# A change to a kernel

A Trainium2 kernel in raw Bass. Each change is traced through the code before it is run; then its result is given, and at the end why.

## The inputs

From the reference program:

~~~python
D_MODEL = 1024
BATCH = 1
SEQ = 128
DEPTH = 1
DEC_BATCH = 1
DEC_SEQ = 512
PAST_LEN = 128
GRID_W = 64
N_HEADS = 8
KV_HEADS = 2
HEAD_DIM = 128
Q_GROUP = N_HEADS // KV_HEADS
ATTN_WIDTH = N_HEADS * HEAD_DIM
KV_WIDTH = KV_HEADS * HEAD_DIM
WINDOW = 128
BLOCK = 128
ROPE_BASE = 10000.0
ROPE_AXIS_FREQS = HEAD_DIM // 4
LRU_WIDTH = 1024
LRU_BLOCKS = 8
LRU_BLOCK_W = LRU_WIDTH // LRU_BLOCKS
LRU_C = 8.0
CONV_W = 4
CONV_PAD_LEFT = 2
PEER_HEADS = 8
N_KEYS = 128
N_EXPERTS = N_KEYS * N_KEYS
PK_DIM = 256
PK_HALF = PK_DIM // 2
PEER_TOPK = 16
PEER_CHUNK = 128
NORM_EPS = 1e-6
NEG_INF = -1e30
IN_COLS = ATTN_WIDTH + 2 * KV_WIDTH + 2 * LRU_WIDTH + 2 * D_MODEL
IN_SPLITS = (ATTN_WIDTH,
             ATTN_WIDTH + KV_WIDTH,
             ATTN_WIDTH + 2 * KV_WIDTH,
             ATTN_WIDTH + 2 * KV_WIDTH + LRU_WIDTH,
             ATTN_WIDTH + 2 * KV_WIDTH + 2 * LRU_WIDTH,
             ATTN_WIDTH + 2 * KV_WIDTH + 2 * LRU_WIDTH + D_MODEL)
~~~

The reference program's inputs, by name, type and shape:

~~~text
x_prompt: float32 [1, 128, 1024]
x_sample: float32 [1, 512, 1024]
c: float32 [1, 1024]
cache_k: float32 [1, 1, 128, 2, 128]
cache_v: float32 [1, 1, 128, 2, 128]
state_h_fwd: float32 [1, 1, 1024]
state_h_bwd: float32 [1, 1, 1024]
c_ctx: float32 [1024]
norm_attn_g: float32 [1, 1024]
norm_ffn_g: float32 [1, 1024]
final_g: float32 [1024]
w_ada: float32 [1, 1024, 6144]
b_ada: float32 [1, 6144]
w_in: float32 [1, 1024, 5632]
attn_sink: float32 [1, 8]
conv_w: float32 [1, 4, 1024]
conv_b: float32 [1, 1024]
lru_w_a: float32 [1, 2, 8, 128, 128]
lru_b_a: float32 [1, 2, 1024]
lru_w_i: float32 [1, 2, 8, 128, 128]
lru_b_i: float32 [1, 2, 1024]
lru_lambda: float32 [1, 2, 1024]
w_attn_o: float32 [1, 1024, 1024]
w_rnn_o: float32 [1, 1024, 1024]
w_out: float32 [1, 1024, 1024]
peer_w_q: float32 [1, 1024, 2048]
peer_keys: float32 [1, 8, 2, 128, 128]
peer_u: float32 [1, 16384, 1024]
peer_v: float32 [1, 16384, 1024]
~~~

## The kernel

This version passes the check below. Parts that the changes do not touch are left out, as marked.

~~~python
from contextlib import ExitStack
import concourse.bass as bass
from concourse import mybir
ALU = mybir.AluOpType
ACT = mybir.ActivationFunctionType
AX_X = mybir.AxisListType.X
F32 = mybir.dt.float32
U32 = mybir.dt.uint32
P = 128
GELU_C = 0.044715
GELU_S = 0.7978845608028654
NEG_BIG = -3.0e38
class Chain:
    def __init__(self, eng, sem):
        self.eng, self.sem, self.n = eng, sem, 0
    def mark(self, ins):
        self.n += 1
        ins.then_inc(self.sem, 1)
        return self.n
    def wait(self, n=None):
        self.eng.wait_ge(self.sem, self.n if n is None else n)
# ... lines 22 to 24 left out
def hybrid_step(nc, ins, outs, ada_scratch):
    y_prompt, y_sample, new_k, new_v, new_hf, new_hb = outs
    D = ins["w_in"].shape[1]
    KD = D // P
    HD = ins["cache_k"].shape[-1]
    NKV = ins["cache_k"].shape[-2]
    NH = ins["attn_sink"].shape[-1]
    G = NH // NKV
    KVW = NKV * HD
    LB = ins["lru_w_a"].shape[2]
    HP = ins["peer_keys"].shape[1] * 2
    PH = HP // 2
    NKEY = ins["peer_keys"].shape[3]
    TOPK = 16
    SLOTS = PH * TOPK
    EPS = 1e-6
    SCALE = float(HD) ** -0.5
    TC = 256
# ... lines 43 to 48 left out
    TOK = [ins["x_prompt"].shape[1], ins["x_sample"].shape[1]]
    NT = [n // P for n in TOK]
    CH0 = [0, NT[0]]
    NCH = sum(NT)
    PHASES = (0, 1)
    CTX = TOK[1]
    bank, use, order = {}, {}, []
    bank_uses = [0] * 8
    def unit(key, b):
        bank[key] = b
        bank_uses[b] += 1
        use[key] = bank_uses[b]
        order.append(key)
# ... lines 62 to 80 left out
    for ph in PHASES:
# ... lines 82 to 86 left out
        def output_units(a, o):
            for m in range(KD):
                unit((ph, o, m), 4 + m % 4)
                if m + AHEAD < KD:
                    unit((ph, a, m + AHEAD), m % AHEAD)
        for j in range(LB):
            unit((ph, "xr", j), 2 * (j % 2))
# ... lines 94 to 100 stand in the diff
                gates(j - 1)
# ... lines 102 to 107 stand in the diff
            unit((ph, "kt"), 1)
        for h in range(NH):
            unit((ph, "q", h), 4 + h % G)
        qs = quads(ph)
        for h in range(G):
            unit((ph, "s", qs[0], h), h)
        for i, q in enumerate(qs):
# ... lines 115 to 150 left out
    WR = 4
    tiles, last_unit = [], {}
    def tile(key, unit_key):
        tiles.append(key)
        last_unit[key] = unit_key
    tile(("keys",), ("keys", HP // 4 - 1))
    for n in ada_first:
        tile(("ada", n), ("ada", n))
    for ph in PHASES:
# ... lines 160 to 165 stand in the diff
                    tile((ph, a, m + AHEAD), (ph, a, m + AHEAD + 1))
        for j in range(0, LB, 2):
            tile((ph, "xr", j), (ph, "xr", j + 1))
            tile((ph, "xg", j), (ph, "xg", j + 1))
            if ph == 0:
                for n in ada_lru[j:j + 2]:
# ... lines 172 to 178 stand in the diff
            tile((ph, "v"), (ph, "kv"))
        for h in range(0, NH, 2):
            tile((ph, "q", h), (ph, "q", h + 1))
        output_tiles("ga", "ao")
        for n in range(D // TC):
            tile((ph, "out", n), (ph, "mix", n, NT[ph] - 1))
        for i in range(0, HP, 2):
            tile((ph, "pq", i), (ph, "pq", i + 1))
# ... lines 187 to 194 stand in the diff
        if key[0] == "ada":
            w, c = ins["w_ada"][0], key[1] * TC
        else:
            ph, what, i = (*key, 0)[:3]
            w_in = ins["w_in"][0]
            w, c = {
                "xr": (w_in, C_XR + i * P), "xg": (w_in, C_XG + i * P),
                "gr": (w_in, C_GR + i * P), "ga": (w_in, C_GA + i * P),
                "k": (w_in, C_K), "v": (w_in, C_V), "q": (w_in, C_Q + i * P),
                "ro": (ins["w_rnn_o"][0], i * P), "ao": (ins["w_attn_o"][0], i * P),
                "out": (ins["w_out"][0], i * TC), "pq": (ins["peer_w_q"][0], i * P),
            }[what]
        return w.rearrange("(k p) n -> p k n", p=P)[:, :, c:c + TC]
    RING = 18
# ... lines 209 to 219 stand in the diff
        by.append("tensor" if table == "v" and (c < NCH - 1 or k % 2 == 0) else "vector")
        taken[by[-1]] += 1
        count_after.append(taken[by[-1]])
    slot_of = [n % EARLY_SLOTS for n in range(EARLY)]
    slot_of += [(EARLY_SLOTS + n) % RING for n in range(len(turns) - EARLY)]
    held_before, fills, landings = [], [0] * RING, []
    holder = [None] * RING
    for n, r in enumerate(slot_of):
        held_before.append(holder[r])
        holder[r] = n
# ... lines 230 to 236 stand in the diff
            return ctx.enter_context(nc.sbuf_tensor(name, shape, dt))
        def sem(name):
            return ctx.enter_context(nc.semaphore(name))
        N1 = TOK[1]
        TILE = KD * TC
        big = sb("big", [P, WR * TILE + 2 * KD * N1])
        w_tile = [big[:, s * TILE:(s + 1) * TILE].rearrange("p (k n) -> p k n", k=KD) for s in range(WR)]
        keys_tile = big[:, slot[("keys",)] * TILE:(slot[("keys",)] + 1) * TILE].rearrange("p (i d) -> p i d", i=HP)
        o_h = WR * TILE
        hT = big[:, o_h:o_h + KD * N1].rearrange("p (k n) -> p k n", k=KD)
# ... lines 247 to 252 left out
        acc = [mix_region[:, (2 + i) * D:(3 + i) * D] for i in range(2)]
# ... lines 254 to 268 left out
        cut = wk(2)[:, 0:P]
# ... lines 270 to 283 left out
        v_sb = attn[:, at_v:at_cos].rearrange("p (t n) -> p t n", n=KVW)
# ... lines 285 to 294 left out
        gf_row = sb("gf_row", [P, 2, D])
# ... lines 296 to 310 left out
        best = sb("best", [P, 3, SLOTS])
        pos = sb("pos", [P, 3, SLOTS], U32)
        sel = sb("sel", [P, 4, SLOTS])
        it_f = sb("it_f", [P, HP, TOPK])
        sred = sb("sred", [P, 2, PH])
        dots = sb("dots", [P, SLOTS])
# ... lines 317 to 322 stand in the diff
        ring += [big[:, i * D:(i + 1) * D] for i in range(WR * TILE // D)]
        ring += [big[:, o_h + KD * N1 + i * D:o_h + KD * N1 + (i + 1) * D] for i in range(KD * N1 // D)]
        assert len(ring) == RING
        late2 = mix_region[:, 2 * D:4 * D].rearrange("p (h n) -> p h n", h=HP)
        late34 = big[:, o_h:o_h + KD * N1].rearrange("p (t h n) -> p t h n", t=2, h=HP)
        psum = [ctx.enter_context(nc.psum_tensor(f"bank{b}", [P, 512], F32)) for b in range(8)]
# ... lines 329 to 331 left out
        bank_free = [sem(f"bank_free{b}") for b in range(8)]
        tile_full = [sem(f"tile_full{s}") for s in range(WR)]
# ... lines 334 to 355 left out
        row0_in = [sem(f"row0_in{r}") for r in range(RING0)]
        slot0_used, sums0_done = sem("slot0_used"), sem("sums0_done")
        row_used = {"vector": sem("vector_row_used"), "tensor": sem("tensor_row_used")}
# ... lines 359 to 361 left out
        sums_full, sums_free = sem("sums_full"), sem("sums_free")
# ... lines 363 to 373 left out
        def values_done(eng, Q, h):
            if h >= 2:
                eng.wait_ge(o_part, (G - 1) * Q + h - 1)
            elif Q:
                eng.wait_ge(bank_full[bank[o_units[Q - 1]]], use[o_units[Q - 1]])
        @block.sync
        def _(sp_):
# ... lines 381 to 388 left out
                (V_CB, ins["conv_b"].rearrange("o (r x) -> (o r) x", x=P)),
                (V_SF, ins["state_h_fwd"].rearrange("b o (r x) -> (b o r) x", x=P)),
                (V_SF + KD, ins["state_h_bwd"].rearrange("b o (r x) -> (b o r) x", x=P)),
            ):
# ... lines 393 to 401 stand in the diff
            load_tile(("keys",))
            sp_.dma_start(cos_sb[:, :], ins["rope_cos"]).then_inc(consts_in, 16)
            sp_.dma_start(sin_sb[:, :], ins["rope_sin"]).then_inc(consts_in, 16)
            sp_.dma_start(mask[:, :, :], ins["mask"].rearrange("p (i n) -> p i n", n=P)).then_inc(consts_in, 16)
# ... lines 406 to 408 left out
            sp_.dma_start(v_sb[:, NT[1], :], ins["cache_v"][0, 0].rearrange("s h d -> s (h d)")).then_inc(kctx_in, 16)
# ... lines 410 to 412 left out
            sp_.dma_start(ada_late[5], ins["b_ada"][0:1, 5 * D:6 * D].partition_broadcast(2)).then_inc(bada_in, 16)
            sp_.dma_start(x_all[:, 0:NT[0], :], ins["x_prompt"][0].rearrange("(t p) d -> p t d", p=P)).then_inc(x_in, 16)
            sp_.dma_start(x_all[:, NT[0]:NCH, :], ins["x_sample"][0].rearrange("(t p) d -> p t d", p=P)).then_inc(x_in, 16)
# ... lines 416 to 424 left out
            sp_.dma_start(ada_scratch[:, 0:2 * D], ada_sb[:, 0:2 * D]).then_inc(ada_saved, 16)
            sp_.wait_ge(ada_saved, 16)
            for ci in range(2):
                sp_.dma_start(mod_rows[2 * KD * ci:2 * KD * (ci + 1), :],
                              ada_scratch[ci, 0:2 * D].rearrange("(r x) -> r x", x=P)).then_inc(mod_in, 16)
            load_tile((0, "xr", 0))
            sp_.wait_ge(ada_ready, len(ada_first))
            sp_.dma_start(ada_scratch[:, 4 * D:5 * D], ada_sb[:, 4 * D:5 * D]).then_inc(ada_saved, 16)
            sp_.wait_ge(ada_saved, 32)
            for ph in PHASES:
                lo = tiles.index((0, "xr", 0)) + 1 if ph == 0 else tiles.index((1, "xr", 0))
                hi = tiles.index((1, "xr", 0)) if ph == 0 else len(tiles)
                for key in tiles[lo:hi]:
                    if key == (1, "xr", 4):
# ... lines 439 to 441 left out
                        sp_.dma_start(ada_scratch[:, 5 * D:6 * D], h2_all[0:2, C1, :]).then_inc(ada_saved, 16)
                        sp_.wait_ge(ada_saved, 64)
                        sp_.dma_start(gf_row[:, 0, :], ada_scratch[0, 5 * D:6 * D].partition_broadcast(P)).then_inc(final_in, 16)
                    if key == (0, "ro", 2):
                        sp_.wait_ge(ada_ready, len(ada_first) + len(ada_lru))
                        sp_.dma_start(ada_scratch[:, 2 * D:4 * D].rearrange("p (c n) -> p c n", c=2), ada_late[2])\
                            .then_inc(ada_saved, 16)
                    if key == (ph, "out", 0):
                        sp_.wait_ge(attn_ready, NKV * sum(NT[:ph + 1]))
                        if ph == 0:
                            sp_.wait_ge(ada_saved, 48)
                        for row, c in ((gate_row, 2), (scale_row, 4), (shift_row, 3)):
                            sp_.dma_start(row, ada_scratch[ph, c * D:(c + 1) * D].partition_broadcast(P)).then_inc(rows_in, 16)
                        sp_.dma_start(ffn_row, ins["norm_ffn_g"][0].partition_broadcast(P)).then_inc(rows_in, 16)
                    load_tile(key)
                    if key == (0, "ga", 0):
                        sp_.wait_ge(v_ready, 2)
                        sp_.dma_start(new_k[0, 0].rearrange("s h d -> s (h d)"), ktok[:, :]).then_inc(saved, 16)
                        sp_.dma_start(new_v[0, 0].rearrange("s h d -> s (h d)"), v_sb[:, 0, :]).then_inc(saved, 16)
                        sp_.wait_ge(saved, 32)
            sp_.wait_ge(sums0_done, 1)
            sp_.dma_start(gf_row[:, 1, :], ada_scratch[1, 5 * D:6 * D].partition_broadcast(P)).then_inc(final_in, 16)
            sp_.dma_start(final_row[:, :], ins["final_g"].partition_broadcast(P)).then_inc(final_in, 16)
            sp_.wait_ge(state_turned, 1)
            sp_.dma_start(new_hf[0, 0].rearrange("(r x) -> r x", x=P), state_out[0:LB, :]).then_inc(saved, 16)
            sp_.dma_start(new_hb[0, 0].rearrange("(r x) -> r x", x=P), state_out[LB:2 * LB, :]).then_inc(saved, 16)
# ... lines 468 to 471 left out
            sp_.wait_ge(saved, 16 * (4 + NCH))
        @block.tensor
        def _(pe):
            todo = list(order)
            stage = [0]
            def open_unit(key):
                assert todo.pop(0) == key, key
                if use[key] > 1:
                    pe.wait_ge(bank_free[bank[key]], use[key] - 1)
                return ps(key)
            def close_unit(key, last):
                last.then_inc(bank_full[bank[key]], 1)
            def arrived(key):
                pe.wait_ge(tile_full[slot[key]], 16 * fill[key])
                return w_tile[slot[key]]
# ... lines 487 to 500 left out
            for i in range(HP // 4):
                u = open_unit(("keys", i))
                for k in range(4):
                    last = nc.tensor.transpose(u[:, k * P:(k + 1) * P], keys_tile[:, 4 * i + k, :], ident[:, :])
# ... lines 505 to 507 left out
            for kv in range(NKV):
                last = nc.tensor.transpose(u[:, kv * P:(kv + 1) * P], ktok[:, kv * P:(kv + 1) * P], ident[:, :])
# ... lines 510 to 512 left out
            def adaln(n):
                w = arrived(("ada", n))
                u = open_unit(("ada", n))
                for k in range(KD):
                    last = nc.tensor.matmul(u[0:2, 0:TC], cond[:, k, :], w[:, k, :], start=(k == 0), stop=(k == KD - 1))
# ... lines 518 to 524 left out
            for ph in PHASES:
                N = TOK[ph]
                def feature_unit(key, w, col, src, n=N):
                    u = open_unit(key)
                    for k in range(KD):
                        last = nc.tensor.matmul(u[:, 0:n], w[:, k, col:col + P], src[:, k, 0:n],
                                                start=(k == 0), stop=(k == KD - 1))
                    close_unit(key, last)
                def norm1(ph):
                    for t in range(NT[ph]):
                        pe.wait_ge(xn_ready, var1(ph, t) + 1)
                        for i in range(2):
                            u = open_unit((ph, "xt", t, i))
                            for k in range(4):
                                last = nc.tensor.transpose(u[:, k * P:(k + 1) * P],
# ... lines 540 to 544 left out
                def gates(j):
                    if j == 0:
                        pe.wait_ge(lru_in, 64 * (ph + 1))
                    pe.wait_ge(xc_ready, LB * ph + j + 1)
                    for g in range(4):
                        d, w = g // 2, g % 2
                        u = open_unit((ph, "gate", j, g))
                        close_unit((ph, "gate", j, g), nc.tensor.matmul(
                            u[:, 0:N], lru_w[:, 2 * w + d, j, :], xc[j % 2][:, 0:N], start=True, stop=True))
                for j in range(LB):
                    wr, wg = arrived((ph, "xr", j - j % 2)), arrived((ph, "xg", j - j % 2))
                    feature_unit((ph, "xr", j), wr, (j % 2) * P, hT)
                    feature_unit((ph, "xg", j), wg, (j % 2) * P, hT)
# ... lines 558 to 571 stand in the diff
                        gates(j - 1)
                gates(LB - 1)
                stage_left()
                def merge_gate(a, m):
                    feature_unit((ph, a, m), arrived((ph, a, m - m % 2)), (m % 2) * P, hT)
                def outputs(a, o):
                    for m in range(KD):
                        feature_unit((ph, o, m), arrived((ph, o, m - m % 2)), (m % 2) * P, featT)
                        if m + AHEAD < KD:
# ... lines 581 to 586 stand in the diff
                    wk_, wv_ = arrived((ph, "k")), arrived((ph, "v"))
                    u = open_unit((ph, "kv"))
                    for w, o in ((wk_, 0), (wv_, KVW)):
                        for k in range(KD):
                            last = nc.tensor.matmul(u[:, o:o + KVW], hT[:, k, 0:P], w[:, k, :],
                                                    start=(k == 0), stop=(k == KD - 1))
                    close_unit((ph, "kv"), last)
                    pe.wait_ge(v_ready, 2)
                    u = open_unit((ph, "kt"))
                    for kv in range(NKV):
                        last = nc.tensor.transpose(u[:, kv * P:(kv + 1) * P], ktok[:, kv * P:(kv + 1) * P], ident[:, :])
# ... lines 598 to 605 left out
                def score_units(q):
# ... lines 607 to 609 left out
                    for h in range(G):
# ... lines 611 to 613 left out
                        last = nc.tensor.matmul(u[:, 0:win], qh, kT[:, kv, lo * P:lo * P + win], start=True, stop=True)
                        if ph:
                            last = nc.tensor.matmul(u[:, win:win + P], qh, kT[:, kv, CTX:CTX + P], start=True, stop=True)
                        close_unit(key, last)
                def turn_values(i):
                    q = qs[i]
                    Q = NKV * CH0[ph] + i
                    pe.wait_ge(o_ready, Q + 1)
                    u = open_unit((ph, "ot", q))
                    for h in range(G):
                        last = nc.tensor.transpose(u[:, h * P:(h + 1) * P], o_sb[Q % 2][:, h * P:(h + 1) * P], ident[:, :])
# ... lines 625 to 627 left out
                for i, q in enumerate(qs):
                    n, kv = q
                    Q = NKV * CH0[ph] + i
# ... lines 631 to 637 left out
                    def values(h):
                        pe.wait_ge(pT_ready[h % 2], G // 2 * Q + h // 2 + 1)
                        for i_, b in enumerate(blocks):
                            last = nc.tensor.matmul(o[:, h * P:(h + 1) * P], pT[h % 2][:, i_ * P:(i_ + 1) * P],
# ... lines 642 to 645 left out
                        else:
                            last.then_inc(o_part, 1)
                    for h in range(G):
# ... lines 649 to 651 left out
                        for i_ in range(len(blocks)):
                            last = nc.tensor.transpose(u[:, i_ * P:(i_ + 1) * P],
# ... lines 654 to 665 left out
                pe.wait_ge(attn_ready, NKV * sum(NT[:ph + 1]))
# ... lines 667 to 669 left out
                def turn_h2(t):
                    pe.wait_ge(xn_ready, var2(ph, t) + 1)
                    for i in range(2):
                        u = open_unit((ph, "h2", t, i))
                        for k in range(4):
                            f = (4 * i + k) * P
                            last = nc.tensor.transpose(u[:, k * P:(k + 1) * P], h2_all[:, CH0[ph] + t, f:f + P], ident[:, :])
                        close_unit((ph, "h2", t, i), last)
                for t in range(NT[ph]):
                    for n in range(D // TC):
# ... lines 680 to 682 left out
                        for k in range(KD):
                            last = nc.tensor.matmul(u[:, 0:TC], mixT[:, k, t * P:(t + 1) * P], w[:, k, :],
# ... lines 685 to 692 left out
                def scores(hp):
                    pe.wait_ge(pq_ready, HP * ph + hp + 1)
                    u = open_unit((ph, "sc", hp))
                    for t in range(NT[ph]):
                        last = nc.tensor.matmul(u[:, t * P:(t + 1) * P], pq_sb[hp % 2][:, t * P:(t + 1) * P],
# ... lines 698 to 709 left out
                if ph == 0:
                    pe.wait_ge(state_ready, 2 * LB)
                    u = open_unit(("state",))
                    close_unit(("state",), nc.tensor.transpose(u[0:2 * LB, 0:P], state[:, :], ident[:, :]))
                end_stage()
            for turn, (table, c, k) in enumerate(turns):
# ... lines 716 to 728 stand in the diff
        @block.scalar
        def _(act):
            chain = Chain(act, act_chain)
            stage = [0]
            def full(key):
                act.wait_ge(bank_full[bank[key]], use[key])
                return ps(key)
# ... lines 736 to 740 left out
            def run(out, in_, func, **kw):
                return nc.scalar.activation(out, in_, func, **kw)
# ... lines 743 to 745 left out
            run(silu_t[:, :], vcols[:, 0:2 * KD], ACT.Tanh, scale=0.5).then_inc(silu_half, 1)
            act.wait_ge(lam_abs, 1)
            run(sp[:, 1, :], sp[:, 0, :], ACT.Exp, scale=-1.0).then_inc(lam_exp, 1)
# ... lines 749 to 751 left out
            act.drain().then_inc(bank_free[bank[("kctx",)]], 1)
            act.drain().then_inc(bank_free[bank[("vcols",)]], 1)
            end_stage()
            def soft(c):
                act.wait_ge(bestdiff, c + 1)
                run(best[:, 1, :], best[:, 1, :], ACT.Exp).then_inc(soft_ready, 1)
            def gelu_dots(c):
                act.wait_ge(dots_ready, c + 1)
                run(gel[:, :], dots[:, :], ACT.Square).then_inc(gsq_ready, 1)
                act.wait_ge(gcub_ready, c + 1)
                run(gel[:, :], gel[:, :], ACT.Tanh, scale=GELU_C * GELU_S).then_inc(gt_ready, 1)
            def final(c):
                act.wait_ge(fvar_ready, c + 1)
                run(nrm[:, 2 * NCH + c, 2:3], nrm[:, 2 * NCH + c, 1:2], ACT.Sqrt).then_inc(fstd_ready, 1)
            for ph in PHASES:
                N = TOK[ph]
                def norm1(ph):
                    for t in range(NT[ph]):
                        v = var1(ph, t)
                        act.wait_ge(var_ready, v + 1)
                        run(nrm[:, v, 2:3], nrm[:, v, 1:2], ACT.Sqrt).then_inc(std_ready, 1)
                    for t in range(NT[ph]):
                        for i in range(2):
                            u = full((ph, "xt", t, i))
                            for k in range(4):
                                f = 4 * i + k
                                last = run(hT[:, f, t * P:(t + 1) * P], u[:, k * P:(k + 1) * P], ACT.Identity,
                                           scale=mod_a[:, ph, f:f + 1], bias=mod_b[:, ph, f:f + 1])
                            last.then_inc(bank_free[bank[(ph, "xt", t, i)]], 1)
# ... lines 781 to 783 left out
                def gelu_in(j):
                    u = full((ph, "xg", j))
                    run(featT[:, j, 0:N], u[:, 0:N], ACT.Square).then_inc(sq_ready, 1)
                    act.wait_ge(cub_ready, LB * ph + j + 1)
                    run(featT[:, j, 0:N], featT[:, j, 0:N], ACT.Tanh, scale=GELU_C * GELU_S).then_inc(gtanh_ready, 1)
                gelu_in(0)
                for j in range(LB):
# ... lines 791 to 801 stand in the diff
                        u = full((ph, "gate", j, 2 * d))
                        run(lt[d][:, 0:N], u[:, 0:N], ACT.Tanh, scale=0.5,
                            bias=half_b[:, d * LB + j:d * LB + j + 1]).then_inc(bank_free[bank[(ph, "gate", j, 2 * d)]], 1)
                        u = full((ph, "gate", j, 2 * d + 1))
                        run(lti[d][:, 0:N], u[:, 0:N], ACT.Tanh, scale=0.5,
                            bias=half_b[:, (2 + d) * LB + j:(2 + d) * LB + j + 1])\
                            .then_inc(bank_free[bank[(ph, "gate", j, 2 * d + 1)]], 1)
                    for d in range(2):
                        i = d * LB + j
                        act.wait_ge(bank_free[bank[(ph, "gate", j, 2 * d + 1)]], use[(ph, "gate", j, 2 * d + 1)])
                        chain.mark(run(lth[d][:, 0:N], lt[d][:, 0:N], ACT.Tanh, scale=sp[:, 7, i:i + 1], bias=sp[:, 7, i:i + 1]))
                        chain.mark(run(la[d][:, 0:N], lt[d][:, 0:N], ACT.Exp, scale=sp[:, 5, i:i + 1], bias=sp[:, 5, i:i + 1]))
                        run(le[d][:, 0:N], lt[d][:, 0:N], ACT.Exp, scale=sp[:, 6, i:i + 1], bias=sp[:, 6, i:i + 1])\
                            .then_inc(e2_ready, 1)
                    for d in range(2):
# ... lines 817 to 822 stand in the diff
                        if m >= 2:
                            act.wait_ge(mix_ready, i - 1)
                        u = full((ph, a, m))
                        chain.link(run(wk(2 + m % 2)[:, 0:N], u[:, 0:N], ACT.Tanh, scale=0.5))
                        act.drain().then_inc(bank_free[bank[(ph, a, m)]], 1)
                        act.drain().then_inc(rg_ready, 1)
                merge("gr", 0)
                if ph == 0:
                    u = full((ph, "kt"))
                    chain.link(run(kT[:, :, 0:P], u[:, 0:KVW].rearrange("p (h s) -> p h s", h=NKV), ACT.Identity))
                    act.drain().then_inc(bank_free[bank[(ph, "kt")]], 1)
                    for h in range(NH):
                        u = full((ph, "q", h))
                        run(featT[:, h, 0:N], u[:, 0:N], ACT.Identity).then_inc(bank_free[bank[(ph, "q", h)]], 1)
# ... lines 837 to 842 left out
                def exps(i):
                    Q = NKV * CH0[ph] + i
                    W = width(qs[i][0])
                    act.wait_ge(neg_ready, Q + 1)
                    run(q_es[:, Q, :], q_dif[:, Q, :], ACT.Exp).then_inc(act_chain, 1)
# ... lines 848 to 853 left out
                for i, q in enumerate(qs):
                    n, kv = q
                    Q = NKV * CH0[ph] + i
                    W = width(n)
                    for h in range(G):
                        u = full((ph, "pt", q, h))
                        values_done(act, Q, h)
                        run(pT[h % 2][:, 0:W], u[:, 0:W], ACT.Identity).then_inc(pT_ready[h % 2], 1)
                        act.wait_ge(pT_ready[h % 2], G // 2 * Q + h // 2 + 1)
                        act.drain().then_inc(bank_free[bank[(ph, "pt", q, h)]], 1)
                    if i + 1 < len(qs):
                        exps(i + 1)
                    for j in ([i - 1] if i else []) + ([i] if i == len(qs) - 1 else []):
                        q = qs[j]
                        u = full((ph, "ot", q))
                        run(featT[:, q[1] * G:(q[1] + 1) * G, q[0] * P:(q[0] + 1) * P],
                            u[:, :].rearrange("p (h s) -> p h s", h=G), ACT.Identity).then_inc(attn_ready, 1)
                        act.drain().then_inc(bank_free[bank[(ph, "ot", q)]], 1)
                end_stage()
                merge("ga", KD)
                for t in range(NT[ph] + 1):
                    if t < NT[ph]:
                        v = var2(ph, t)
                        act.wait_ge(var_ready, v + 1)
                        run(nrm[:, v, 2:3], nrm[:, v, 1:2], ACT.Sqrt).then_inc(std_ready, 1)
                    for i in range(2 if t else 0):
                        u = full((ph, "h2", t - 1, i))
                        run(featT[:, 4 * i:4 * i + 4, (t - 1) * P:t * P], u[:, :].rearrange("p (k s) -> p k s", k=4),
                            ACT.Identity).then_inc(bank_free[bank[(ph, "h2", t - 1, i)]], 1)
# ... lines 883 to 885 left out
                def spread(hp):
# ... lines 887 to 889 left out
                    run(scores_now[hp % 2], u[:, 0:P], ACT.Identity).then_inc(score_ready, 1)
                    run(late2[:, hp, :], u[:, P:2 * P], ACT.Identity)
                    run(late34[:, :, hp, :], u[:, 2 * P:4 * P].rearrange("p (t n) -> p t n", t=2), ACT.Identity)\
                        .then_inc(bank_free[bank[(ph, "sc", hp)]], 1)
                for hp in range(HP):
                    u = full((ph, "pq", hp))
                    if hp >= 2:
                        s = (ph, "sc", hp - 2)
                        act.wait_ge(bank_full[bank[s]], use[s])
                    chain.link(run(pq_sb[hp % 2][:, 0:N], u[:, 0:N], ACT.Identity))
                    act.drain().then_inc(bank_free[bank[(ph, "pq", hp)]], 1)
                    act.drain().then_inc(pq_ready, 1)
                    if ph and hp:
                        spread(hp - 1)
                if ph:
                    spread(HP - 1)
# ... lines 906 to 930 stand in the diff
                    final(0)
                for c in v_chunk:
                    final(c)
        @block.vector
        def _(dve):
            V = nc.vector
            chain = Chain(dve, dve_chain)
            link, mark = chain.link, chain.mark
            stage = [0]
            def full(key):
                dve.wait_ge(bank_full[bank[key]], use[key])
                return ps(key)
            def free(key):
                dve.drain().then_inc(bank_free[bank[key]], 1)
# ... lines 945 to 989 left out
            def add_bias(n):
# ... lines 991 to 997 left out
                V.tensor_tensor(out, u[0:2, 0:TC], bias, ALU.add).then_inc(ada_ready, 1)
# ... lines 999 to 1008 left out
            end_stage()
            served = [None]
            gelu0 = [False]
# ... lines 1012 to 1018 stand in the diff
                    if s_ < SLOTS:
                        V.tensor_tensor_reduce(ring0[r], ring0[r], h2_all[:, 0, :], 1.0, 0.0, ALU.mult, ALU.add,
                                               dots[:, s_:s_ + 1]).then_inc(slot0_used, 1)
                    else:
                        a_, w_ = acc0[s_ % 2], gw[:, 0, s_ - SLOTS:s_ - SLOTS + 1]
                        if s_ < SLOTS + 2:
                            V.tensor_scalar(a_, ring0[r], w_, None, ALU.mult).then_inc(slot0_used, 1)
                        else:
                            dve.wait_ge(slot0_used, RING0 + s_ - 1)
                            V.scalar_tensor_tensor(a_, ring0[r], w_, a_, ALU.mult, ALU.add).then_inc(slot0_used, 1)
                    served[0] += 1
            next_turn = [0]
            def rows(n):
                for turn in range(next_turn[0], next_turn[0] + n):
                    table, c, k = turns[turn]
# ... lines 1034 to 1036 left out
                    if table == "u":
                        dve.wait_ge(row_in[r], landings[turn])
                        V.tensor_tensor_reduce(ring[r], ring[r], h2_all[:, c, :], 1.0, 0.0, ALU.mult, ALU.add,
                                               dots[:, k:k + 1]).then_inc(row_used["vector"], 1)
                    else:
                        a_ = acc[k // 2 % 2]
                        if k >= 4:
                            dve.wait_ge(row_used["vector"], count_after[turn - 4])
                        dve.wait_ge(row_in[r], landings[turn])
                        V.scalar_tensor_tensor(a_, ring[r], gw[:, c, k:k + 1], a_, ALU.mult, ALU.add)\
                            .then_inc(row_used["vector"], 1)
                next_turn[0] += n
            def gelu_dots(c):
                if c == 0:
                    serve(SLOTS)
                    dve.wait_ge(slot0_used, RING0 + SLOTS)
# ... lines 1053 to 1141 left out
            for ph in PHASES:
                N = TOK[ph]
                def norm1(ph):
                    for t in range(NT[ph]):
                        v = var1(ph, t)
                        if t >= 2:
                            u = (ph, "xt", t - 2, 1)
                            dve.wait_ge(bank_full[bank[u]], use[u])
# ... lines 1150 to 1165 left out
                def conv(j):
# ... lines 1167 to 1170 left out
                    if j >= 2:
                        s = (ph, "gate", j - 2, 3)
                        dve.wait_ge(bank_full[bank[s]], use[s])
# ... lines 1174 to 1192 left out
                for j in range(LB):
# ... lines 1194 to 1212 left out
                    if ph == 0:
                        V.tensor_copy(state[:, j:j + 1], lt[0][:, N - 1:N]).then_inc(state_ready, 1)
                        V.tensor_copy(state[:, LB + j:LB + j + 1], lt[1][:, 0:1]).then_inc(state_ready, 1)
# ... lines 1216 to 1238 left out
                if ph == 0:
                    u = full((ph, "kv"))
                    V.tensor_copy(ktok[:, :], u[:, 0:KVW]).then_inc(v_ready, 1)
                    V.tensor_copy(v_sb[:, 0, :], u[:, KVW:2 * KVW]).then_inc(v_ready, 1)
# ... lines 1243 to 1251 left out
                def soft(q):
                    n = q[0]
                    kv = q[1]
                    Q = NKV * CH0[ph] + quads(ph).index(q)
# ... lines 1256 to 1274 left out
                for i, q in enumerate(qs):
                    Q = NKV * CH0[ph] + i
# ... lines 1277 to 1284 left out
                    if Q >= 2:
                        prev = ot_units[Q - 2]
                        dve.wait_ge(bank_full[bank[prev]], use[prev])
                    V.tensor_tensor(o_sb[Q % 2].rearrange("p (h d) -> p h d", h=G),
                                    u[:, :].rearrange("p (h d) -> p h d", h=G),
                                    q_inv[:, Q, :].unsqueeze(2).to_broadcast([P, G, P]), ALU.mult).then_inc(o_ready, 1)
                    dve.wait_ge(o_ready, Q + 1)
                    free((ph, "o", q))
                    serve(2)
                end_stage()
                serve(16)
                merge("ga", "ao", KD)
                dve.wait_ge(rows_in, 64 * (ph + 1))
                link(V.scalar_tensor_tensor(scale_row, scale_row, 1.0, ffn_row, ALU.add, ALU.mult))
                for t in range(NT[ph]):
                    c = CH0[ph] + t
                    for n in range(D // TC):
                        u = full((ph, "mix", n, t))
                        x = x_all[:, c, n * TC:(n + 1) * TC]
                        link(V.scalar_tensor_tensor(mix_tmp[:, 0:TC], u[:, 0:TC], 0.5, gate_row[:, n * TC:(n + 1) * TC],
                                                    ALU.mult, ALU.mult))
                        free((ph, "mix", n, t))
                        link(V.tensor_tensor(x, x, mix_tmp[:, 0:TC], ALU.add))
# ... lines 1308 to 1314 stand in the diff
                    v = var2(ph, t)
                    variance(v, x_all[:, c, :], h2_all[:, c, :])
                    dve.drain().then_inc(var_ready, 1)
                    dve.wait_ge(std_ready, v + 1)
# ... lines 1319 to 1342 left out
                if ph == 0:
                    u = full(("state",))
                    link(V.tensor_copy(state_out[:, :], u[0:2 * LB, 0:P]))
                    free(("state",))
                    dve.drain().then_inc(state_turned, 1)
                end_stage()
                if ph == 0:
                    routed(0)
# ... lines 1351 to 1357 stand in the diff
                    for i, h in enumerate(halves):
                        link(V.tensor_tensor(acc[0][:, h], psum[2 * (c % 2) + i][:, :], acc[0][:, h], ALU.add))
# ... lines 1360 to 1391 stand in the diff
                        add_peer(c)
                        final(c, acc[1])
        @block.gpsimd
        def _(pool):
            g = nc.gpsimd
            def fetch(table, c, k, dst, landed):
# ... lines 1398 to 1408 stand in the diff
                    pool.wait_ge(head_ready, PH * c + k // TOPK + 1)
                if turn == EARLY:
                    pool.wait_ge(tiles_left, 1)
                if before is not None:
                    pool.wait_ge(row_used[by[before]], count_after[before])
                fetch(table, c, k, ring[r], row_in[r])
# ... lines 1415 to 1429 left out
    before = np.where(k >= q, 0.0, -1e30).astype(np.float32)
    after = np.where(k <= q, 0.0, -1e30).astype(np.float32)
# ... lines 1432 to 1438 left out
def kernel(**inputs):
# ... lines 1440 to 1447 left out
    for name, a in given.items():
        arrays[f"in_{name}_dram"] = a
        ins[name] = nc.dram_tensor(f"in_{name}_dram", a.shape, _mybir.dt.from_np(a.dtype), kind="ExternalInput").ap()
    for i, (shape, dtype) in enumerate(_OUTS):
        dt = _mybir.dt.from_np(_np.dtype(dtype))
        outs.append(nc.dram_tensor(f"out_{i}_dram", shape, dt, kind="ExternalOutput").ap())
# ... lines 1454 to 1457 left out
~~~

## The check

Each version is built for the chip and then run in the instruction-level simulator with its race detector on. The run must end, and the outputs must be finite and agree with the reference within bounds. A version can fail by a data race, a semaphore race, a deadlock, NaN or inf, wrong values, a read of memory that it has not written, or a refusal by the build. The simulator fills memory that was never written with NaN and refuses most reads of bytes that still belong to an earlier tile.

## Change 1, to the kernel above

~~~diff
--- before.py
+++ after.py
@@ -94,7 +94,6 @@
             unit((ph, "xg", j), 2 * (j % 2) + 1)
             if ph and j >= LB - NKV:
                 unit((ph, "k", j - LB + NKV), 2 * ((j + 1) % 2))
-                unit((ph, "v", j - LB + NKV), 2 * ((j + 1) % 2) + 1)
             if ph == 0:
                 unit(("ada", ada_lru[j]), 7)
             if j:
@@ -102,6 +101,9 @@
         gates(LB - 1)
         for m in range(AHEAD):
             unit((ph, "gr", m), m % AHEAD)
+        if ph:
+            for i in range(NT[1] // 2):
+                unit((ph, "v", i), 4 + i)
         output_units("gr", "ro")
         if ph == 0:
             unit((ph, "kv"), 0)
@@ -160,6 +162,8 @@
         def output_tiles(a, o):
             for m in range(0, AHEAD, 2):
                 tile((ph, a, m), (ph, a, m + 1))
+            if ph and a == "gr":
+                tile((ph, "v"), (ph, "v", NT[1] // 2 - 1))
             for m in range(0, KD, 2):
                 tile((ph, o, m), (ph, o, m + 1))
                 if m + AHEAD < KD:
@@ -172,7 +176,6 @@
                     tile(("ada", n), ("ada", n))
         if ph:
             tile((ph, "k"), (ph, "k", NKV - 1))
-            tile((ph, "v"), (ph, "v", NT[1] // 2 - 1))
         output_tiles("gr", "ro")
         if ph == 0:
             tile((ph, "k"), (ph, "kv"))
@@ -187,8 +190,14 @@
             for hp in (i, i + 1):
                 if ph == 0 and hp in ada_after:
                     tile(("ada", ada_after[hp]), ("ada", ada_after[hp]))
-    slot = {key: i % WR for i, key in enumerate(tiles)}
-    fill = {key: i // WR + 1 for i, key in enumerate(tiles)}
+    WR1 = 3
+    slot, fill, fills_of, in_slot, tile_before = {}, {}, [0] * WR, [None] * WR, {}
+    n0 = tiles.index((1, "xr", 0))
+    for i, key in enumerate(tiles):
+        b = i % WR if i < n0 else (i - n0) % WR1
+        fills_of[b] += 1
+        slot[key], fill[key], tile_before[key] = b, fills_of[b], in_slot[b]
+        in_slot[b] = key
     def tile_source(key):
         if key == ("keys",):
             return ins["peer_keys"][0].rearrange("h t n d -> n (h t) d")
@@ -209,11 +218,46 @@
     C1 = CH0[1]
     steps = [[("u", C1)]] + [[("u", c + 1), ("v", c)] for c in range(C1, NCH - 1)] + [[("v", NCH - 1)]]
     DIAGS = 4
-    SOFT_AT = 96
+    SOFT_LAG = 22
+    FRONT_V = SLOTS // 2
     PIECES = PH + 4
     EARLY_SLOTS, EARLY = 6, 36
     EARLY_ROWS = 2
-    turns = [(*step[n % len(step)], n // len(step)) for step in steps for n in range(len(step) * SLOTS)]
+    late_v = SLOTS - FRONT_V
+    first_turns = [("u", C1, k) for k in range(EARLY)]
+    for i in range(SLOTS - EARLY):
+        first_turns.append(("u", C1, EARLY + i))
+        n0, n1 = (j * late_v // (SLOTS - EARLY) for j in (i, i + 1))
+        first_turns += [("v", 0, FRONT_V + k) for k in range(n0, n1)]
+    step_turns = [first_turns] + [[(*step[n % len(step)], n // len(step)) for n in range(len(step) * SLOTS)]
+                                  for step in steps[1:]]
+    turns = [turn for part in step_turns for turn in part]
+    diffs_at, begin = {}, 0
+    for step, part in zip(steps, step_turns):
+        done = EARLY_ROWS * (2 * PH - 2) if begin == 0 else 0
+        if step[0][0] == "u" and step[0][1] + 1 < NCH:
+            diffs_at[step[0][1] + 1] = begin + done + (len(part) - done) * PH // PIECES
+        begin += len(part)
+    u_end = {c: n for n, (table, c, k) in enumerate(turns) if table == "u" and k == SLOTS - 1}
+    PIECES = PH + 4
+    EARLY_SLOTS, EARLY = 6, 36
+    EARLY_ROWS = 2
+    late_v = SLOTS - FRONT_V
+    first_turns = [("u", C1, k) for k in range(EARLY)]
+    for i in range(SLOTS - EARLY):
+        first_turns.append(("u", C1, EARLY + i))
+        n0, n1 = (j * late_v // (SLOTS - EARLY) for j in (i, i + 1))
+        first_turns += [("v", 0, FRONT_V + k) for k in range(n0, n1)]
+    step_turns = [first_turns] + [[(*step[n % len(step)], n // len(step)) for n in range(len(step) * SLOTS)]
+                                  for step in steps[1:]]
+    turns = [turn for part in step_turns for turn in part]
+    diffs_at, begin = {}, 0
+    for step, part in zip(steps, step_turns):
+        done = EARLY_ROWS * (2 * PH - 2) if begin == 0 else 0
+        if step[0][0] == "u" and step[0][1] + 1 < NCH:
+            diffs_at[step[0][1] + 1] = begin + done + (len(part) - done) * PH // PIECES
+        begin += len(part)
+    u_end = {c: n for n, (table, c, k) in enumerate(turns) if table == "u" and k == SLOTS - 1}
     taken = {"vector": 0, "tensor": 0}
     by, count_after = [], []
     for table, c, k in turns:
@@ -230,7 +274,9 @@
         fills[r] += 1
         landings.append(16 * fills[r])
     last_by_tensor = {c: k for (table, c, k), b in zip(turns, by) if b == "tensor"}
-    RING0 = 5
+    first_by_tensor = {c: SLOTS - len([1 for (_, c_, _), b in zip(turns, by) if b == "tensor" and c_ == c])
+                       if c == 0 else 0 for c in last_by_tensor}
+    RING0 = 7
     assert NT[0] == 1
     with ExitStack() as ctx:
         def sb(name, shape, dt=F32):
@@ -317,6 +363,7 @@
         gel = sb("gel", [P, SLOTS])
         ring0_more = sb("ring0_more", [P, 2, D])
         ring0 = [h2_all[:, c, :] for c in range(C1 + 1, NCH)] + [ring0_more[:, i, :] for i in range(2)]
+        ring0 += [big[:, WR1 * TILE + i * D:WR1 * TILE + (i + 1) * D] for i in range(2)]
         assert len(ring0) == RING0
         acc0 = [gf_row[:, 1, :], final_row[:, :]]
         ring = [attn[:, i * D:(i + 1) * D] for i in range(4)] + [ring0_more[:, i, :] for i in range(2)]
@@ -393,9 +440,8 @@
                 sp_.dma_start(vrows[r0:r0 + src.shape[0], :], src).then_inc(vrows_in, 16)
             sp_.dma_start(ident[:, :], ins["ident"]).then_inc(consts_in, 16)
             def load_tile(key):
-                i = tiles.index(key)
-                if i >= WR:
-                    u = last_unit[tiles[i - WR]]
+                if tile_before[key] is not None:
+                    u = last_unit[tile_before[key]]
                     sp_.wait_ge(bank_full[bank[u]], use[u])
                 dst = keys_tile if key == ("keys",) else w_tile[slot[key]]
                 sp_.dma_start(dst, tile_source(key)).then_inc(tile_full[slot[key]], 16)
@@ -558,14 +604,6 @@
                     if ph and j >= LB - NKV:
                         i = j - LB + NKV
                         feature_unit((ph, "k", i), arrived((ph, "k")), i * P, hT)
-                        wv_ = arrived((ph, "v"))
-                        u = open_unit((ph, "v", i))
-                        for t in range(2):
-                            for k in range(KD):
-                                last = nc.tensor.matmul(u[:, t * KVW:(t + 1) * KVW],
-                                                        hT[:, k, (2 * i + t) * P:(2 * i + t + 1) * P], wv_[:, k, :],
-                                                        start=(k == 0), stop=(k == KD - 1))
-                        close_unit((ph, "v", i), last)
                     if ph == 0:
                         adaln(ada_lru[j])
                     if j:
@@ -581,6 +619,15 @@
                             merge_gate(a, m + AHEAD)
                 for m in range(AHEAD):
                     merge_gate("gr", m)
+                for i in range(NT[1] // 2 if ph else 0):
+                    wv_ = arrived((ph, "v"))
+                    u = open_unit((ph, "v", i))
+                    for t in range(2):
+                        for k in range(KD):
+                            last = nc.tensor.matmul(u[:, t * KVW:(t + 1) * KVW],
+                                                    hT[:, k, (2 * i + t) * P:(2 * i + t + 1) * P], wv_[:, k, :],
+                                                    start=(k == 0), stop=(k == KD - 1))
+                    close_unit((ph, "v", i), last)
                 others_left()
                 outputs("gr", "ro")
                 if ph == 0:
@@ -716,13 +763,13 @@
                 if by[turn] != "tensor":
                     continue
                 r, n = slot_of[turn], count_after[turn]
-                if k == 0 and c - C1 >= 2:
-                    pe.wait_ge(sums_free, c - C1 - 1)
+                if k == first_by_tensor[c] and c >= 2:
+                    pe.wait_ge(sums_free, c - 1)
                 pe.wait_ge(diag_ready, n)
                 pe.wait_ge(row_in[r], landings[turn])
                 for i in range(2):
                     last = nc.tensor.matmul(psum[2 * (c % 2) + i][:, :], diag[:, (n - 1) % DIAGS, :],
-                                            ring[r][:, i * 512:(i + 1) * 512], start=(k == 0), stop=(k == last_by_tensor[c]))
+                                            ring[r][:, i * 512:(i + 1) * 512], start=(k == first_by_tensor[c]), stop=(k == last_by_tensor[c]))
                 last.then_inc(row_used["tensor"], 1)
                 if k == last_by_tensor[c]:
                     pe.drain().then_inc(sums_full, 1)
@@ -791,11 +838,6 @@
                     B = LB * ph + j
                     if j + 1 < LB:
                         gelu_in(j + 1)
-                    i = j + 1 - (LB - NKV)
-                    if ph and 0 <= i < NKV:
-                        u = full((ph, "v", i))
-                        run(v_sb[:, 2 * i:2 * i + 2, :], u[:, :].rearrange("p (t n) -> p t n", t=2), ACT.Identity)\
-                            .then_inc(bank_free[bank[(ph, "v", i)]], 1)
                     if j:
                         act.wait_ge(lru_done, B)
                     for d in range(2):
@@ -817,6 +859,10 @@
                         act.wait_ge(w_ready, 2 * B + d + 1)
                         run(le[d][:, 0:N], le[d][:, 0:N], ACT.Sqrt, scale=0.25).then_inc(root_ready, 1)
                 end_stage()
+                for i in range(NT[1] // 2 if ph else 0):
+                    u = full((ph, "v", i))
+                    run(v_sb[:, 2 * i:2 * i + 2, :], u[:, :].rearrange("p (t n) -> p t n", t=2), ACT.Identity)\
+                        .then_inc(bank_free[bank[(ph, "v", i)]], 1)
                 def merge(a, j0):
                     for m in range(KD):
                         i = 2 * KD * ph + j0 + m
@@ -906,25 +952,31 @@
                 end_stage()
                 if ph == 0:
                     soft(0)
-            def diags(c, k0, k1):
-                for turn, (table, c_, k) in enumerate(turns):
-                    if by[turn] != "tensor" or c_ != c or not k0 <= k < k1:
+            def diags(t0, t1):
+                for turn in range(t0, t1):
+                    table, c, k = turns[turn]
+                    if by[turn] != "tensor":
                         continue
                     n = count_after[turn] - 1
                     if n >= DIAGS:
                         act.wait_ge(row_used["tensor"], n - DIAGS + 1)
                     run(diag[:, n % DIAGS, :], ident[:, :], ACT.Identity, scale=gw[:, c, k:k + 1]).then_inc(diag_ready, 1)
             soft(C1)
-            for step in steps:
+            first = 0
+            for step, part in zip(steps, step_turns):
                 v_chunk = [c for table, c in step if table == "v"]
                 u_chunk = [c for table, c in step if table == "u"]
                 for c in v_chunk:
                     act.wait_ge(gw_ready, c - C1 + 1)
-                    diags(c, 0, SOFT_AT)
+                end = first + len(part)
                 if u_chunk and u_chunk[0] + 1 < NCH:
+                    middle = diffs_at[u_chunk[0] + 1] + SOFT_LAG
+                    diags(first, middle)
                     soft(u_chunk[0] + 1)
-                for c in v_chunk:
-                    diags(c, SOFT_AT, SLOTS)
+                    diags(middle, end)
+                else:
+                    diags(first, end)
+                first = end
                 for c in u_chunk:
                     gelu_dots(c)
                 if step is steps[0]:
@@ -1012,7 +1064,7 @@
             def serve(n):
                 for _ in range(n):
                     s_ = served[0]
-                    if s_ is None or s_ == 2 * SLOTS or (s_ == SLOTS and not gelu0[0]):
+                    if s_ is None or s_ == SLOTS + FRONT_V or (s_ == SLOTS and not gelu0[0]):
                         return
                     r = s_ % RING0
                     dve.wait_ge(row0_in[r], 16 * (s_ // RING0 + 1))
@@ -1308,7 +1360,7 @@
                         serve(2)
                     if ph and t == 1:
                         serve(2 * SLOTS)
-                        dve.wait_ge(slot0_used, RING0 + 2 * SLOTS)
+                        dve.wait_ge(slot0_used, RING0 + SLOTS + FRONT_V)
                         dve.wait_ge(final_in, 16)
                         add_sums(0, acc0)
                         dve.drain().then_inc(sums0_done, 1)
@@ -1351,7 +1403,7 @@
                     dve.drain().then_inc(slot0_used, RING0)
                     served[0] = 0
             def add_peer(c):
-                dve.wait_ge(sums_full, c - C1 + 1)
+                dve.wait_ge(sums_full, c + 1)
                 halves = [slice(i * 512, (i + 1) * 512) for i in range(2)]
                 if c == NCH - 1:
                     dve.wait_ge(row_used["vector"], count_after[-1])
@@ -1360,32 +1412,34 @@
                     add_sums(c, acc)
                 else:
                     for i, h in enumerate(halves):
-                        mark(V.tensor_tensor(acc[0][:, h], psum[2 * (c % 2) + i][:, :], gf_row[:, 1, h], ALU.mult))
+                        mark(V.tensor_tensor(acc[0][:, h], psum[2 * (c % 2) + i][:, :],
+                                             gf_row[:, 0 if c < NT[0] else 1, h], ALU.mult))
                     chain.wait()
                     dve.drain().then_inc(sums_free, 1)
                     link(V.tensor_tensor(x_all[:, c, :], x_all[:, c, :], acc[0], ALU.add))
             routed(C1)
             first = 0
-            for step in steps:
-                n_turns = len(step) * SLOTS
+            for step, part in zip(steps, step_turns):
                 if step is steps[-1]:
                     for a_ in acc:
                         link(V.memset(a_, 0.0))
-                left = n_turns - (next_turn[0] - first)
+                start = next_turn[0]
+                left = first + len(part) - start
                 if step[0][0] == "u" and step[0][1] + 1 < NCH:
                     for piece in range(PIECES):
                         route(step[0][1] + 1, piece)
                         rows(left * (piece + 1) // PIECES - left * piece // PIECES)
                 else:
                     rows(left)
-                first += n_turns
+                first += len(part)
                 for table, c in step:
                     if table == "u":
-                        dve.wait_ge(row_used["vector"], count_after[first - len(step)])
+                        dve.wait_ge(row_used["vector"], count_after[u_end[c]])
                         gelu_dots(c)
                         dve.drain().then_inc(gw_ready, 1)
                 if step is steps[0]:
                     dve.wait_ge(final_in, 48)
+                    add_peer(0)
                     final(0, hot[:, 0:D])
                 for table, c in step:
                     if table == "v":
@@ -1398,11 +1452,11 @@
                 g.indirect_dma_start(dst, None, ins["peer_" + table][0],
                                      bass.IndirectOffsetOnAxis(ap=eidx[:, c, k:k + 1], axis=0)).then_inc(landed, 16)
             pool.wait_ge(head_ready, PH)
-            for n in range(2 * SLOTS):
+            for n in range(SLOTS + FRONT_V):
                 r = n % RING0
                 pool.wait_ge(slot0_used, n + 1)
                 fetch("u" if n < SLOTS else "v", 0, n % SLOTS, ring0[r], row0_in[r])
-            pool.wait_ge(slot0_used, RING0 + 2 * SLOTS)
+            pool.wait_ge(slot0_used, RING0 + SLOTS + FRONT_V)
             for turn, (table, c, k) in enumerate(turns):
                 r, before = slot_of[turn], held_before[turn]
                 if table == "u" and k % TOPK == 0:
~~~

### Trace

1. Inventory, in diff order.
 - Order list: phase-1 `v` units leave banks 1 and 3 in the j loop and follow the first `gr` units, on banks 4 and 5.
 - Tile list: the `v` tile moves after the first `gr` tiles. Phase 1 uses `WR1 = 3` slots, with `slot`, `fill` and `tile_before` rebuilt.
 - Turns: `FRONT_V = 64`, `first_turns`, `diffs_at`, `u_end` (the block is pasted twice). `first_by_tensor` is new and RING0 goes 5 to 7.
 - `ring0` gains two rows of `big` at `WR1 * TILE`.
 - `load_tile` waits on `tile_before`.
 - TensorE: `v` matmuls move, and the `sums_free` wait and start flag change. ScalarE: the `v_sb` copies move after `end_stage()`, and `diags` goes by turn range.
 - VectorE: the serve limit becomes 192, `add_peer` waits on `c + 1`, and `add_peer(0)` is added. GpSimd: 192 early fetches.

2. Unit order. TensorE pops `todo` in the order gates(7), gr 0.., v 0, v 1, then outputs. The list holds gates(LB-1), gr m, `unit((ph, "v", i), 4 + i)`, then `output_units`. `NT[1] // 2` = 2 in both, so the assert holds.

3. Does anyone order `v_sb` before its reader? The ScalarE copy increments `bank_free` of bank 4 or 5. TensorE's next units there, `unit((ph, o, m), 4 + m % 4)` with m = 0 and 1, wait for it in `open_unit`. The values matmuls come later on TensorE. Closed by `pe.wait_ge(bank_free[bank[key]], use[key] - 1)`.

4. Could ScalarE and TensorE block each other around the moved `v`? ScalarE reads `v` before its `gr` merge. TensorE issues the first `gr` units and `v` before any output, and those need only banks released by the LRU stage. No cycle appears in the printed lines; `others_left` is not printed.

5. Pasted block: the second copy recomputes the same names from the same constants. It has no effect.

6. Turn arithmetic. NT = [1, 4], NCH = 5, C1 = 1. `first_turns` has 36 + 92 u turns + 64 v turns = 192. Chunk 0's v turns have k = 64..127. All go to TensorE because c < 4, so `first_by_tensor[0]` = 128 - 64 = 64 and the first matmul on banks 0 and 1 has start set. The front takes k = 0..63 through `serve`, so every slot is covered once.

7. `sums_full` values: chunk 0 gives 1 and chunk 1 gives 2, matching `dve.wait_ge(sums_full, c + 1)`. `sums_free`: chunk 2 reuses banks 0 and 1 and waits for 1, which `add_peer(0)` gives; chunk 3 waits for 2. These agree.

8. Can ScalarE hang in `diags(first, middle)` before `soft(2)`? `done` = 2·14 = 28, so `diffs_at[2]` = 28 + 164·8//12 = 137 and middle = 159. The last diag before 159 needs a tensor row four tensor turns back, near turn 148. Its fetch needs the holder 18 turns earlier, near 130, below the 137 turns VectorE runs by piece 7. That closes, as far as the printed part of `route` shows.

9. `ring0` rows 5 and 6 are `big` columns 6144 to 8191, which is tile slot 3. Phase 1 never loads slot 3. The first fetch waits for `slot0_used`, raised by VectorE after `routed(0)`, which follows phase-0 scores and so the last phase-0 weight reads. The same bytes later serve as ring slots 12 and 13, fetched after `pool.wait_ge(slot0_used, RING0 + SLOTS + FRONT_V)`: 7 + 192 = 199, the total VectorE produces. No SBUF growth results, as the rows lie in `big`.

10. Three slots in phase 1, numbering tiles from n0. xr0 s0, xg0 s1, xr2 s2, xg2 s0, xr4 s1, xg4 s2, xr6 s0, xg6 s1, k s2. At j = 6 TensorE needs xr6, xg6 and k together: three distinct slots. k waits for unit xg 5, already done. Then gr0 s0 waits for xr 7, gr2 s1 for xg 7, and v s2 for k 1. Each is issued before its consumer.

11. Output tiles, taking AHEAD as 4 (its definition is not printed): ro0 s0 waits for gr 1, gr4 s1 for gr 3, ro2 s2 for v 1, gr6 s0 for ro 1, ro4 s1 for gr 5, ro6 s2 for ro 3. TensorE at m = 2 needs ro2 and gr6, and ro 1 is complete. The q tiles are used in pairs and also proceed. The ga/ao group repeats the gr/ro pattern.

12. The `out` tiles: how many must be resident at once? They are listed by `for n in range(D // TC): tile((ph, "out", n), (ph, "mix", n, NT[ph] - 1))`, so four consecutive tiles, each kept until mix unit (n, t = 3). Four consecutive indices mod 3 must repeat: out0 and out3 share a slot, whatever the starting index. With the count above, out0..out3 are tiles 30..33, in slots 0, 1, 2, 0.

13. Who needs out3, and when? TensorE runs `for t in range(NT[ph]): for n in range(D // TC):`, t outermost, multiplying with `w[:, k, :]`. VectorE consumes in the same order, `full((ph, "mix", n, t))` inside t then n. The line that sets `w` is left out, but the product at (t, n) needs the 256 columns of tile n, and `arrived` is the accessor everywhere else. So at t = 0 TensorE uses out0, out1, out2, then needs out3.

14. When does out3 load? `load_tile((1, "out", 3))` has `tile_before` = (1, "out", 0), whose last unit is (1, "mix", 0, 3). The Sync queue executes `sp_.wait_ge(bank_full[bank[u]], use[u])` before the DMA. That unit closes only at t = 3, n = 0, which TensorE reaches after (t = 0, n = 3). TensorE waits in `pe.wait_ge(tile_full[slot[key]], 16 * fill[key])` for a DMA that Sync has not started. Can an earlier fill satisfy it? No: out3's `fill` is one above out0's.

15. Does phase 0 escape? There `i % WR` still gives four slots and NT[0] = 1, so mix (n, 0) releases each tile at once. The block arises only in phase 1 with t up to 3. Other engines cannot break it: VectorE is waiting on mix (3, 0), and GpSimd never touches `tile_full`.

16. Weighing. The moved `v`, the seven-row ring and the chunk-0 turns close on printed lines. The four-tile working set in three slots blocks on every schedule and involves only Sync and TensorE. Nothing earlier was found as a race or a bad read. The forecast is a hang in phase 1's mixing projection at t = 0, n = 3.

Verdict before the run: it deadlocks (chance of passing: 4 in 100).

### Result

The version deadlocked.

~~~text
DeadlockException: Deadlock detected!
simulate(): machine quiescent with 18 timeline(s) still parked — deadlock:
  core 0 I-10315: parked on SemWait { wait: SyncWait { sync_type: semaphore, id: 103, ant_name: Some("bank_full3"), wait_mode: sem_ge_imm, wait_value: Some(34), wait_reg: None }, receive_overhead_ns: 7 }
  core 0 I-14182: parked on SemWait { wait: SyncWait { sync_type: semaphore, id: 197, ant_name: Some("head_ready"), wait_mode: sem_ge_imm, wait_value: Some(9), wait_reg: None }, receive_overhead_ns: 8 }
  core 0 I-2872: parked on SemWait { wait: SyncWait { sync_type: semaphore, id: 116, ant_name: Some("tile_full0"), wait_mode: sem_ge_imm, wait_value: Some(464), wait_reg: None }, receive_overhead_ns: 12 }
  core 0 I-310: parked on SemWait { wait: SyncWait { sync_type: semaphore, id: 100, ant_name: Some("bank_full0"), wait_mode: sem_ge_imm, wait_value: Some(48), wait_reg: None }, receive_overhead_ns: 0 }
  core 0 I-6469: parked on SemWait { wait: SyncWait { sync_type: semaphore, id: 141, ant_name: Some("var_ready"), wait_mode: sem_ge_imm, wait_value: Some(7), wait_reg: None }, receive_overhead_ns: 8 }
[cut]
~~~

## Trying a fix

Steps 12 to 14 found this. TensorE's likely entry is `tile_full0` at 464, 16 times fill 29, which is `(1, "out", 3)` in slot 0. `WR1 = 3` set it off. Reloading the `out` tiles per t keeps the three slots and the seven rows. The message is cut.

~~~diff
--- before.py
+++ after.py
@@ -184,6 +184,7 @@
             tile((ph, "q", h), (ph, "q", h + 1))
         output_tiles("ga", "ao")
-        for n in range(D // TC):
-            tile((ph, "out", n), (ph, "mix", n, NT[ph] - 1))
+        for t in range(NT[ph]):
+            for n in range(D // TC):
+                tile((ph, "out", n) + ((t,) if t else ()), (ph, "mix", n, t))
         for i in range(0, HP, 2):
             tile((ph, "pq", i), (ph, "pq", i + 1))
@@ -728,4 +729,5 @@
                         key = (ph, "mix", n, t)
                         u = open_unit(key)
+                        w = arrived((ph, "out", n) + ((t,) if t else ()))
                         for k in range(KD):
                             last = nc.tensor.matmul(u[:, 0:TC], mixT[:, k, t * P:(t + 1) * P], w[:, k, :],
~~~

Each `out` tile now leaves after one mix unit, so out3 waits for mix (0, 0), which is already issued. Phase 1 loads 16 such tiles instead of four, in the order of use, and `tile_source` ignores the fourth key element. SBUF does not grow. A left-out `arrived((ph, "out", n))` would wait for an older fill, which is harmless. The main risk is a second fault in the expert turns, which never ran. Chance of passing: 77 in 100.

The patched version passed the check.

The run confirms the cause and the reload: phase 1 passes with three slots and seven rows (not run on a chip). The patch cures the fault, since each tile now leaves after one mix unit. It gives up holding `out` tiles across t, at 12 more loads. Holding two tiles and passing the other two through the third slot would also fit, with 10 loads in all, but it would need another slot assignment than `(i - n0) % WR1`. That a left-out line calls `arrived((ph, "out", n))` is supported by the parked `tile_full0` wait; the patch does not rest on it.

## Why change 1 failed

The rule comes from the code: `load_tile` cannot fill a slot until the last unit of the tile before it closes, so the tiles that one pass of a loop nest keeps live must not outnumber the slots. Before the change phase 1 had four slots for the four `out` tiles. The semaphore cycle is in the program, so a chip would hang too (not run).

The trace in hindsight. Steps 12 to 14 decided it, and they hold. Step 13 rested on the left-out line that sets `w`; the parked `tile_full0` wait supports it. Step 11 assumed AHEAD = 4, which the tile count does not depend on. Steps 7 and 8 lie beyond the stall, and so does the refetch of ring slots 12 and 13 in step 9. The total of 199 in step 9 was reached before it: the parked wait for `head_ready` at 9 is GpSimd's at turn 0, which comes after its wait for `slot0_used`. The `v_sb` reads of step 3 come before the stall too; the patched version keeps the moved `v`, the seven rows and the chunk-0 turns and passes, still with three slots in phase 1.

To carry over. When a change cuts the slots of a weight ring, count for each loop nest how many tiles stay live until their last unit. An outer loop over tokens holds every tile of the inner loop at once, and that number must not exceed the slots, unless the tiles are loaded again for each pass.
